# A change to a kernel

A Trainium2 kernel in Tile for eight cores. Each change is traced through the code before it is run; then its result is given, and at the end why.

## The inputs

From the reference program:

~~~python
D_MODEL = 1024
BATCH = 1
SEQ = 512
DEPTH = 2
GRID_W = 64
CTX_LEN = 256
EPS = 1e-6
N_HEADS = 8
N_KV_HEADS = 2
GQA_GROUP = N_HEADS // N_KV_HEADS
HEAD_DIM = 64
AXIS_DIM = HEAD_DIM // 2
ATT_W = N_HEADS * HEAD_DIM
KV_W = N_KV_HEADS * HEAD_DIM
ATT_SCALE = HEAD_DIM ** -0.5
ROPE_THETA = 10000.0
Q_BLOCK = 128
SC_W = 512
CONV_K = 3
HY_W = 512
HY_ORDER = 2
HY_BANDS = 16
HY_EMB = 1 + 2 * HY_BANDS
HY_FH = 64
HY_FAST_DECAY = 0.3
HY_SLOW_DECAY = 1.5
HY_DECAY_TARGET = 1e-2
PEER_HEADS = 8
PEER_NKEYS = 128
PEER_N = PEER_NKEYS * PEER_NKEYS
PEER_DK = 128
PEER_TOPK = 16
PEER_CHUNK = 128
Q0 = 0
K0 = Q0 + ATT_W
V0 = K0 + KV_W
SC0 = V0 + KV_W
HY0 = SC0 + 3 * SC_W
GT0 = HY0 + (HY_ORDER + 1) * HY_W
IN_W = GT0 + 3 * D_MODEL
kernel_name = 'hybrid_attn_conv_hyena_peer_dit'
~~~

The reference program's inputs, by name, type and shape, before any split over the cores:

~~~text
x: bfloat16 [1, 512, 1024]
c: bfloat16 [1, 1024]
ctx: bfloat16 [1, 256, 1024]
c_ctx: bfloat16 [1024]
w_mod: bfloat16 [2, 1024, 6144]
b_mod: bfloat16 [2, 6144]
g_norm1: bfloat16 [2, 1024]
g_norm2: bfloat16 [2, 1024]
w_in: bfloat16 [2, 1024, 6912]
q_gain: bfloat16 [2, 64]
k_gain: bfloat16 [2, 64]
sc_conv_w: bfloat16 [2, 3, 512]
hy_conv_w: bfloat16 [2, 3, 1536]
hy_conv_b: bfloat16 [2, 1536]
hy_w1: bfloat16 [2, 33, 64]
hy_b1: bfloat16 [2, 64]
hy_f1: bfloat16 [2, 64]
hy_w2: bfloat16 [2, 64, 64]
hy_b2: bfloat16 [2, 64]
hy_f2: bfloat16 [2, 64]
hy_w3: bfloat16 [2, 64, 2048]
hy_decay: bfloat16 [2, 2, 512]
hy_bias: bfloat16 [2, 2, 512]
w_br_att: bfloat16 [2, 512, 1024]
w_br_sc: bfloat16 [2, 512, 1024]
w_br_hy: bfloat16 [2, 512, 1024]
w_out: bfloat16 [2, 1024, 1024]
peer_wq: bfloat16 [2, 1024, 1024]
peer_subkeys: bfloat16 [2, 8, 2, 128, 64]
peer_u: bfloat16 [2, 16384, 1024]
peer_v: bfloat16 [2, 16384, 1024]
g_final: bfloat16 [1024]
~~~

## The kernel

This version passes the check below. Parts that the changes do not touch are left out, as marked.

~~~python
import math
import numpy as np
import concourse.bass as bass
from concourse import mybir
F32 = mybir.dt.float32
F16 = mybir.dt.float16
BF16 = mybir.dt.bfloat16
I32 = mybir.dt.int32
AF = mybir.ActivationFunctionType
OP = mybir.AluOpType
AX = mybir.AxisListType
RG = [list(range(8))]
EPS = 1e-6
ALL = ("core_a", "core_b", "hbm")
Q0, K0, V0, SC0, HY0, GT0 = 0, 512, 640, 768, 2304, 3840
def input_shard_spec():
    return {
        "w_mod": (None, None, ALL),
        "b_mod": (None, ALL),
        "peer_u": (None, ALL, None),
        "peer_v": (None, ALL, None),
        "hy_decay": (None, None, ALL),
        "hy_bias": (None, None, ALL),
        "sc_conv_w": (None, None, ALL),
    }
def _dft(L):
    t = np.arange(L)[:, None].astype(np.float64)
    f = (np.arange(L)[None, :] + 0.5) * (2 * np.pi / (2 * L))
    c, s = np.cos(t * f), -np.sin(t * f)
    tc_n = L // 128
    fw = np.stack([c, s], 1).reshape(tc_n, 128, 2, L).transpose(1, 0, 2, 3)
    iv = np.stack([c.T, s.T], 1).reshape(tc_n, 128, 2, L).transpose(1, 0, 2, 3)
    return np.ascontiguousarray(fw).astype(np.float16), np.ascontiguousarray(iv).astype(np.float16)
def _ztab(L):
    t = np.linspace(0.0, 1.0, L, dtype=np.float32)[:, None]
    w = (2.0 * math.pi * np.arange(L, dtype=np.float32)[:, None] / L).astype(np.float32)
    b = np.linspace(1e-4, 15, 16, dtype=np.float32)[None, :]
    z = np.concatenate([t, np.cos(b * w), -np.sin(b * w)], -1)
    return np.ascontiguousarray(z.T).astype(np.float32)
# ... lines 40 to 53 left out
def kernel(tc, ins, outs):
# ... lines 55 to 57 left out
    V, S, G, T = nc.vector, nc.scalar, nc.gpsimd, nc.tensor
    def exch(dst, src, **kw):
        with tc.collective(replica_groups=RG, shared_outs=[dst], sems=1) as cc:
            (sem,) = cc.sems
            inc = cc.remote_dma_broadcast_einops(dst, src, remote_sem=sem, **kw)
            cc.wait_inc(sem, inc, acquire=[dst])
    class Coll:
        def __init__(self, outs, n=None):
            self.cm = tc.collective(replica_groups=RG, shared_outs=outs, sems=n or len(outs))
            self.cc = self.cm.__enter__()
            self.sems = list(self.cc.sems)
        def send(self, dst, src, **kw):
            sem = self.sems.pop(0)
            inc = self.cc.remote_dma_broadcast_einops(dst, src, remote_sem=sem, **kw)
            self.cc.wait_inc(sem, inc, acquire=[dst])
        def close(self):
            assert not self.sems
            self.cm.__exit__(None, None, None)
    from contextlib import ExitStack
    es = ExitStack()
    perm = es.enter_context(tc.tile_pool(name="perm", bufs=1))
    psum = es.enter_context(tc.tile_pool(name="psum", bufs=1, space=bass.MemoryType.PSUM))
    def ps(shape, dt=F32, bufs=8):
        return psum.tile(shape, dt, tag="ps", bufs=bufs, name="ps", padded_shape=None)
    def rsqrt_ip(pool, x, shape, tag):
        y = pool.tile(shape, F32, name=tag + "y", tag=tag + "y")
        t = pool.tile(shape, F32, name=tag + "t", tag=tag + "t")
        y, t = y[:], t[:]
        V.tensor_scalar(out=y.bitcast(I32), in0=x.bitcast(I32), scalar1=-0.5, scalar2=float(0x5F3759DF),
                        op0=OP.mult, op1=OP.add)
        for it in range(2):
            V.tensor_tensor(out=t, in0=y, in1=y, op=OP.mult)
            V.scalar_tensor_tensor(out=t, in0=t, scalar=-0.5, in1=x, op0=OP.mult, op1=OP.mult)
            V.scalar_tensor_tensor(out=y if it < 1 else x, in0=t, scalar=1.5, in1=y, op0=OP.add, op1=OP.mult)
    epsT = perm.tile([128, 2], F32, name="epsT")
    V.memset(epsT[:], EPS)
    def warm_sqrt(after):
        S.activation(epsT[0:1, 1:2], after, AF.Sqrt)
    def rsqrt_mean(dst, src, count):
        S.activation(dst, src, AF.Sqrt, scale=1.0 / count, bias=epsT[0:dst.shape[0], 0:1])
        V.reciprocal(dst, dst)
    rowh = perm.tile([4, 128], BF16, name="rowh")
    for i, nm in enumerate(("hy_b1", "hy_f1", "hy_b2", "hy_f2")):
        G.dma_start(rowh[i:i + 1, :].rearrange("o (l n) -> o l n", l=2), ins[nm].rearrange("(o l) n -> o l n", o=1))
    ident = perm.tile([128, 128], F32, name="ident")
# ... lines 103 to 105 left out
    identb = perm.tile([128, 128], BF16, name="identb")
    V.tensor_copy(identb[:], ident[:])
    identh = perm.tile([128, 128], F16, name="identh")
    V.tensor_copy(identh[:], ident[:])
    onesh = perm.tile([128, 128], F16, name="onesh")
    V.memset(onesh[:], 1.0)
    onesb = perm.tile([128, 128], BF16, name="onesb")
    V.memset(onesb[:], 1.0)
    rows = perm.tile([52, 128], BF16, name="rows")
# ... lines 115 to 118 left out
    iota128 = perm.tile([96, 128], I32, name="iota128")
    iotaX = perm.tile([128, 128, 8], F16, name="iotaX")
    vecs = perm.tile([128, 60], F32, name="vecs")
    w_in_t, wst = {}, {}
    def load_w_in(l, gate=None):
        t = perm.tile([128, 8, 1024], BF16, tag="w_in", name="w_in")
# ... lines 125 to 137 left out
    def load_wqkv(l, dst):
        for i in range(2):
            nc.sync.dma_start(dst[:, 4 * i:4 * i + 4, :],
                              ins["w_in"][l, 512 * i:512 * i + 512, 0:768].rearrange("(k p) n -> p k n", p=128))
        return dst
    def load_wbr(l):
        t = perm.tile([128, 3, 4, 1024], BF16, tag="wbr", name="wbr")
        for i, br in enumerate(("w_br_att", "w_br_sc", "w_br_hy")):
            nc.sync.dma_start(t[:, i], ins[br][l].rearrange("(p q) d -> p q d", q=4))
        return t
    def load_rows(name, l, tag, dst=None):
        if dst is None:
            dst = perm.tile([128, 8, 1024], BF16, tag=tag, name=tag + "r")
        for i in range(2):
            nc.sync.dma_start(dst[:, 4 * i:4 * i + 4, :],
                              ins[name][l, 512 * i:512 * i + 512, :].rearrange("(k p) d -> p k d", p=128))
        return dst
    modT = [perm.tile([128, 48, 2], F32, name=f"modT{l}") for l in range(2)]
    boot = perm.tile([128, 16384], BF16, tag="uT", name="boot")
    wm0 = boot[:, 0:6144].rearrange("p (k n) -> p k n", k=8)
    att_p = {0: tc.tile_pool(name="att0", bufs=1), 1: tc.tile_pool(name="att1", bufs=1)}
    att0 = att_p[0].__enter__()
    own0 = tc.tile_pool(name="own0", bufs=1)
    own0p = own0.__enter__()
    filt0 = tc.tile_pool(name="filt0", bufs=1)
    fp0 = filt0.__enter__()
    zt = fp0.tile([33, 768], F32, name="zt")
    w3b = fp0.tile([128, 512], BF16, name="w3b")
    V.memset(w3b[:], 0.0)
    crow = perm.tile([16, 128], BF16, name="crow")
# ... lines 168 to 172 left out
    xo = perm.tile([128, 1024], BF16, name="xo", tag="ust")
# ... lines 174 to 178 left out
    cT = perm.tile([128, 8, 4], F16, name="cT")
    th = fp0.tile([16, 128], F32, name="th")
    S.activation(th[:], crow[:], AF.Tanh, scale=0.5)
    S.dma_start(zt[:], nc.inline_tensor(np.concatenate([_ztab(512), _ztab(256)], 1), name="zt")[:, :])
    w1b = fp0.tile([33, 2, 64], BF16, name="w1b")
    S.dma_start(w1b[:], ins["hy_w1"].rearrange("l k n -> k l n"))
    w2b = fp0.tile([128, 128], BF16, name="w2b")
# ... lines 186 to 189 left out
    tneg = fp0.tile([128, 6], F32, name="tneg")
    S.dma_start(tneg[:], nc.inline_tensor(np.ascontiguousarray(-tt), name="tneg")[:, :])
    decb = fp0.tile([128, 2, 2, 64], BF16, name="decb")
    S.dma_start(decb[:], ins["hy_decay"][:, :, :].partition_broadcast(128))
    hbias = perm.tile([128, 2, 2, 64], BF16, name="hbias")
    S.dma_start(hbias[:], ins["hy_bias"][:, :, :].partition_broadcast(128))
    sil = fp0.tile([16, 128], F32, name="sil")
    V.tensor_scalar(out=sil[:], in0=th[:], scalar1=1.0, scalar2=0.5, op0=OP.add, op1=OP.mult)
    V.tensor_tensor(out=sil[:], in0=sil[:], in1=crow[:], op=OP.mult)
# ... lines 199 to 202 left out
    V.tensor_tensor(out=cT[:, :, 2:4], in0=cpv, in1=cT[:, :, 0:2], op=OP.subtract)
    def modulation(l, wm):
        mown = perm.tile([128, 6, 2], F32, name=f"mown{l}")
        mall = perm.tile([128, 8, 12], F32, name=f"mall{l}")
# ... lines 207 to 211 left out
        V.tensor_tensor(out=mown[:], in0=mps[:, :, 0:2],
                        in1=vecs[:, 40 + 6 * l:46 + 6 * l].unsqueeze(2).to_broadcast([128, 6, 2]), op=OP.add)
        V.tensor_tensor(out=mown[:], in0=mown[:], in1=mps[:, :, 2:4], op=OP.add)
        exch(mall[:], mown[:].rearrange("p j c -> p (j c)"), repeat="R p f -> S p R f")
        return mall
    def modulation_end(l, mall):
        m = modT[l]
        V.tensor_copy(m[:].rearrange("p (r j) c -> p r (j c)", r=8), mall[:])
        for base, row in ((8, 8 * l), (32, 16 + 8 * l)):
            sl = m[:, base:base + 8, :]
            V.tensor_scalar(out=sl, in0=sl, scalar1=1.0, scalar2=None, op0=OP.add)
            V.tensor_tensor(out=sl, in0=sl, in1=vecs[:, row:row + 8].unsqueeze(2).to_broadcast([128, 8, 2]),
                            op=OP.mult)
# ... lines 225 to 229 left out
    def expand(pool, l, base, n, name, t=None):
        if t is None:
            t = pool.tile([128, 8, 96], F32, name=name, tag=name)
        V.tensor_copy(t[:, :, 0:64], modT[l][:, base:base + 8, 0:1].to_broadcast([128, 8, 64]))
        if n == 96:
            V.tensor_copy(t[:, :, 64:96], modT[l][:, base:base + 8, 1:2].to_broadcast([128, 8, 32]))
        return t
    w1f = fp0.tile([33, 128], F32, name="w1f")
    V.tensor_copy(w1f[:], w1b[:].rearrange("p l n -> p (l n)"))
    w2f = fp0.tile([128, 128], F32, name="w2f")
    V.tensor_copy(w2f[:], w2b[:])
    ff = fp0.tile([128, 4], F32, name="ff")
    for i in range(2):
        V.tensor_scalar(out=ff[:, 2 * i:2 * i + 1], in0=vecs[:, 53 + 2 * i:54 + 2 * i], scalar1=1.0 / (2 * math.pi),
                        scalar2=None, op0=OP.mult)
        V.tensor_tensor(out=ff[:, 2 * i + 1:2 * i + 2], in0=vecs[:, 52 + 2 * i:53 + 2 * i],
                        in1=ff[:, 2 * i:2 * i + 1], op=OP.mult)
    adec = fp0.tile([128, 2, 2, 64], F32, name="adec")
# ... lines 248 to 250 left out
    def const_after(pool, value, src, name):
        c = pool.tile([128, 1], F32, name=name)
        n = src.shape[0]
        if n < 128:
            V.memset(c[:], value)
        V.tensor_scalar(out=c[0:n], in0=src, scalar1=0.0, scalar2=value, op0=OP.mult, op1=OP.add)
        return c[:]
    def filter_taps():
        win = fp0.tile([128, 6, 4, 64], F32, name="win")
# ... lines 260 to 263 left out
        M = 12582912.0
        cur, w = zt, w1f
        for st in range(2):
            u = fp0.tile([128, 768], F32, name="u", tag="u")
# ... lines 268 to 273 left out
            kq = fp0.tile([128, 768], F32, name="kq", tag="kq")
            V.tensor_scalar(out=kq[:], in0=u[:], scalar1=order["mcol"] if st else M, scalar2=None, op0=OP.add)
            V.scalar_tensor_tensor(out=u[:], in0=kq[:], scalar=M, in1=u[:], op0=OP.subtract, op1=OP.subtract)
            hs = fp0.tile([128, 768], F16 if st else F32, name="hs", tag=f"hs{st}")
# ... lines 278 to 322 left out
    def filter_dft(l, L, fw):
        nt = L // 128
        K = perm.tile([128, nt, 3, 2, 64], F32, name=f"K{l}_{L}")
        filt[(l, L)] = K
        rn = rns[(l, L)].unsqueeze(1).to_broadcast([128, 2, 128])
        bias = hbias[:, l].rearrange("p o c -> p (o c)").unsqueeze(1).to_broadcast([128, 2, 128])
        for f2 in range(nt // 2):
            pk = ps([128, 2, 2, 128])
            for fi in range(2):
                f = f2 * 2 + fi
                for ri in range(2):
                    for t in range(nt):
                        T.matmul(pk[:, fi, ri], lhsT=fw[:, t, ri, f * 128:(f + 1) * 128], rhs=abs_[(l, L)][:, ri, t],
                                 start=(t == 0), stop=(t == nt - 1))
            Kf = K[:, 2 * f2:2 * f2 + 2].rearrange("p f i o c -> p f i (o c)")
            for i in range(2):
# ... lines 339 to 343 left out
    xT = perm.tile([128, 8, 96], F32, name="xT")
    def rstd_of(pool, src, n, mid=None, fast=True):
        sq = pool.tile([128, 8, 96], BF16, name="sq", tag="sq")
# ... lines 347 to 354 left out
        r = pool.tile([128, 96], F32, name="rs", tag="rs")
# ... lines 356 to 358 left out
        V.tensor_scalar(out=r[:, 0:n], in0=pr[:, 0:n], scalar1=1.0 / 1024, scalar2=EPS, op0=OP.mult, op1=OP.add)
        rsqrt_ip(pool, r[:, 0:n], [128, n], "rq")
        return r
    def load_cw(l):
        cwr = perm.tile([8, 128], BF16, name="cwr", tag="cwr")
        V.memset(cwr[:], 0.0)
        hw, hb, sw = ins["hy_conv_w"], ins["hy_conv_b"], ins["sc_conv_w"]
        nc.sync.dma_start(cwr[0:3, 0:64], hw[l, :, bass.ds(pid * 64, 64)])
        nc.sync.dma_start(cwr[0:3, 64:128], hw[l, :, bass.ds(512 + pid * 64, 64)])
        nc.sync.dma_start(cwr[3:4, 0:64], hb[l:l + 1, bass.ds(pid * 64, 64)])
        nc.sync.dma_start(cwr[3:4, 64:128], hb[l:l + 1, bass.ds(512 + pid * 64, 64)])
        nc.sync.dma_start(cwr[4:7, 0:64], sw[l])
        nc.sync.dma_start(cwr[4:7, 64:128], hw[l, :, bass.ds(1024 + pid * 64, 64)])
        nc.sync.dma_start(cwr[7:8, 64:128], hb[l:l + 1, bass.ds(1024 + pid * 64, 64)])
        return cwr
    def own_qkv(l, pool, coll, dsts, hi, lo, mid=None, between=None):
        gain = pool.tile([96, 2, 64], BF16, name="gain")
        G.dma_start(gain[:, 0, :], ins["q_gain"][l].partition_broadcast(96))
        G.dma_start(gain[:, 1, :], ins["k_gain"][l].partition_broadcast(96))
        rope = (pool.tile([96, 128], F32, name="rope")[:] if l else boot[0:96, 12032:12288].bitcast(F32)).rearrange(
# ... lines 379 to 382 left out
        def tile_at(o, p, sh, dt, name):
            if l:
                return pool.tile([p] + sh, dt, name=name, tag="sqo" if name == "xw" else name)
            m = int(np.prod(sh)) * (2 if dt == F32 else 1)
            v = boot[0:p, o:o + m].bitcast(dt)
            return v.rearrange("p (a b) -> p a b", a=sh[0]) if len(sh) == 2 else v
        cg = pool.tile([96, 2, 64], F32, name="cg")
        V.tensor_tensor(out=cg[:], in0=gain[:], in1=rope[:, 0:1].to_broadcast([96, 2, 64]), op=OP.mult)
        sg = pool.tile([96, 2, 2, 2, 16], F32, name="sg")
        gsw = gain[:].rearrange("p q (h k c) -> p q h k c", h=2, k=2)
# ... lines 393 to 413 left out
        rs = pool.tile([96, 10], F32, name="rso")
        V.reduce_sum(out=rs[:], in_=sq[:].rearrange("p (h c) -> p h c", c=64), axis=AX.X)
        rsqrt_mean(rs[:], rs[:], 64)
        xn = (pool.tile([96, 640], F32, name="xn")[:] if l else boot[0:96, 10752:12032].bitcast(F32)).rearrange(
            "p (h c) -> p h c", c=64)
        V.tensor_tensor(out=xn[:, 0:8], in0=pq[:].rearrange("p (h c) -> p h c", c=64),
                        in1=rs[:, 0:8].unsqueeze(2).to_broadcast([96, 8, 64]), op=OP.mult)
        V.tensor_tensor(out=xn[:, 8:10], in0=pk[:, 0:128].rearrange("p (h c) -> p h c", c=64),
                        in1=rs[:, 8:10].unsqueeze(2).to_broadcast([96, 2, 64]), op=OP.mult)
# ... lines 423 to 426 left out
        xr = (pool.tile([96, 640], F32, name="xr", tag="GT")[:] if l else boot[0:96, 9216:10496].bitcast(F32)).rearrange(
# ... lines 428 to 431 left out
        for q, (a, b) in enumerate(((0, 8), (8, 10))):
            m = b - a
            V.tensor_tensor(out=xr[:, a:b], in0=xn[:, a:b], in1=cg[:, q:q + 1].to_broadcast([96, m, 64]), op=OP.mult)
            for k in range(2):
                V.tensor_tensor(out=xwv[:, a:b, :, k], in0=xnv[:, a:b, :, 1 - k],
                                in1=sg[:, q, :, k].unsqueeze(1).to_broadcast([96, m, 2, 16]), op=OP.mult)
        V.tensor_tensor(out=xr, in0=xr, in1=xw[:], op=OP.add)
        if mid is not None:
            mid()
        split = lo is not None
        kd, kw = (128, 192) if split else (64, 96)
        sL = tile_at(1792, kd, [8, 64], F16, "sL")
        sC = tile_at(2304, kd, [8, 32], F16, "sC") if split else None
        sK = tile_at(2560, kd, [8, kw], F16, "sK")
        if split:
            G.memset(sK[64:128, :, 96:192], 0.0)
        ptk = ps([64, 2, 96])
        for g in range(2):
            T.transpose(ptk[:, g], xr[:, 8 + g], ident[0:96, 0:96])
        ptq = [ps([64, 4, 96]) for _ in range(2)]
        for g in range(2):
            for i in range(4):
                T.transpose(ptq[g][:, i], xr[:, 4 * g + i], ident[0:96, 0:96])
        skv = sK[:].rearrange("p (g i) t -> p g i t", g=2)
        bc = ptk[:].unsqueeze(2).to_broadcast([64, 2, 4, 96])
        if split:
            khl = pool.tile([64, 2, 2, 96], F16, name="khl")
            S.activation(khl[:, 0], ptk[:], AF.Copy)
            V.tensor_tensor(out=khl[:, 1], in0=ptk[:], in1=khl[:, 0], op=OP.subtract)
            kb = [khl[:, i].unsqueeze(2).to_broadcast([64, 2, 4, 96]) for i in range(2)]
            S.activation(skv[0:64, :, :, 0:96], kb[0], AF.Copy)
            V.tensor_copy(skv[0:64, :, :, 96:192], kb[1])
            V.tensor_copy(skv[64:128, :, :, 0:96], kb[0])
        else:
            S.activation(skv[:], bc, AF.Copy)
        qTL, qTC, kk, vv = dsts
        a2a = {"rearrange": "R p S f -> S p R f"}
        coll.send(kk, sK[:], **a2a)
        for g in range(2):
            pt = ptq[g]
            for dst, a, b in ((sL, 0, 64), (sC, 64, 96)):
                if dst is None:
                    continue
                S.activation(dst[0:64, 4 * g:4 * g + 4], pt[:, :, a:b], AF.Copy)
                if split:
                    V.tensor_tensor(out=dst[64:128, 4 * g:4 * g + 4], in0=pt[:, :, a:b],
                                    in1=dst[0:64, 4 * g:4 * g + 4], op=OP.subtract)
        coll.send(qTL, sL[:], **a2a)
        coll.send(vv, vs[:], rearrange="R (q a) S f -> S (R a) q f", sizes={"a": 16})
        if split:
            coll.send(qTC, sC[:], **a2a)
            order["done"] = sC[:, 7, 31:32]
    def open_start(l, apo):
        hall = perm.tile([128, 8, 8, 96], F16, tag="hall", name="hall")
        if l == 0:
            qTL = apo.tile([128, 8, 64], F16, name="qTL", tag="qTL")[:]
            qTC = apo.tile([128, 8, 32], F16, name="qTC", tag="qTC")[:]
            kk = apo.tile([128, 8, 192], F16, name="kk", tag="kk")[:]
            vv = apo.tile([128, 6, 64], F16, name="vv", tag="vv")[:]
            return hall, (qTL, qTC, kk, vv), Coll([hall[:], qTL, qTC, kk, vv])
        d = perm.tile([128, 3072], F16, tag="K0_512", name="dst1")
        qTL = d[0:64, 0:512].rearrange("p (r t) -> p r t", r=8)
        kk = d[0:64, 512:1280].rearrange("p (r t) -> p r t", r=8)
        vv = d[:, 1280:1664].rearrange("p (q t) -> p q t", q=6)
        return hall, (qTL, None, kk, vv), Coll([hall[:], d[:]], 4)
    def mix(l, apo, ap, hall, qkv, dft, cwr, fillers):
        nown = 96 if l == 0 else 64
        wi = w_in_t[l]
        seqs = [("L", 512, 0, 64, 1)] + ([("C", 256, 64, 96, 0)] if l == 0 else [])
        ysend = apo.tile([64, 8, 2, nown], F16, name="ysend", tag="ysend")
        ysenh = apo.tile([64, 8, nown], F16, name="ysenh", tag="ysenh")
        acc = apo.tile([128, 8, nown], F32, name="macc", tag="macc")
        gsend = apo.tile([128, 8, 3, nown], F16, name="gsend", tag="gsend")
        qTL, qTC, kk, vv = qkv
        split = l == 0
        ko = kk.rearrange("p R (h q a) -> p h q R a", h=2 if split else 1, a=16)
        def attn():
            yield from attend([0, 1, 2, 3], [(0, 4), (4, 6)], [0, 1, 2, 3, 4, 5], ysend[:, :, 0, 0:64])
            if l == 0:
                yield from attend([4, 5], [(4, 6)], [4, 5], ysend[:, :, 0, 64:96])
            mstate["coll"].send(yr[:].rearrange("p q b t -> p q (b t)"), ysend[:].rearrange("p s b t -> p s (b t)"),
                                rearrange="R (a q) S f -> S (R a) q f", sizes={"a": 16})
            for _ in range(3):
                yield
            wbr = wbr_t[l]
            for br in range(2):
                for h in range(2):
                    pm = ps([128, 4, nown])
                    for d4 in range(4):
                        for b in range(4):
                            dc = h * 4 + d4
                            T.matmul(pm[:, d4], lhsT=wbr[:, br, b, dc * 128:(dc + 1) * 128], rhs=yr[:, b, br, :],
                                     start=(b == 0), stop=(b == 3))
                    sl = slice(h * 4, h * 4 + 4)
                    gg = gr[:, sl, br, :]
                    if br == 0:
                        V.scalar_tensor_tensor(out=acc[:, sl], in0=gg, scalar=1.0, in1=pm[:], op0=OP.add, op1=OP.mult)
                    else:
                        tmp = ap.tile([128, 4, nown], F32, name="mtm", tag="mtm")
                        V.scalar_tensor_tensor(out=tmp[:], in0=gg, scalar=1.0, in1=pm[:], op0=OP.add, op1=OP.mult)
                        V.tensor_tensor(out=acc[:, sl], in0=acc[:, sl], in1=tmp[:], op=OP.add)
                    yield
        def attend(qtiles, kranges, ktiles, outs_):
            nk = sum(b - a for a, b in kranges) * 128
            nq = len(qtiles) * 128
            pT = ap.tile([128, 6, 512], F16, name="pT", tag="pT", bufs=1)
            def scores(qt):
                q = (qTL.rearrange("p R t -> p (R t)")[:, qt * 128:qt * 128 + 128] if qt < 4 else
                     qTC.rearrange("p R t -> p (R t)")[:, (qt - 4) * 128:(qt - 3) * 128])
                pss = []
                mx = ap.tile([128, 4], F32, name="mx", tag="mx", bufs=3)
                for i, (k0, k1) in enumerate(kranges):
                    kn = (k1 - k0) * 128
                    pp = ps([128, 512])
                    T.matmul(pp[:, 0:kn], lhsT=q, rhs=ko[:, 0, k0:k1], start=True, stop=not split)
                    if split:
                        T.matmul(pp[:, 0:kn], lhsT=q, rhs=ko[:, 1, k0:k1], start=False, stop=True)
                    V.reduce_max(out=mx[:, i:i + 1], in_=pp[:, 0:kn], axis=AX.X)
                    pss.append(pp)
                return pss, mx
            nxt = scores(qtiles[0])
            yield
            for qi, qt in enumerate(qtiles):
                pss, mx = nxt
                if len(kranges) == 2:
                    V.tensor_tensor(out=mx[:, 0:1], in0=mx[:, 0:1], in1=mx[:, 1:2], op=OP.max)
                V.tensor_scalar(out=mx[:, 2:3], in0=mx[:, 0:1], scalar1=-0.125, scalar2=None, op0=OP.mult)
                sm = ap.tile([128, 4], F32, name="sm", tag="sm", bufs=3)
                P = ap.tile([128, 768], F16, name="P", tag="P", bufs=2)
                o = 0
                for i, (k0, k1) in enumerate(kranges):
                    kn = (k1 - k0) * 128
                    S.activation(P[:, o:o + kn], pss[i][:, 0:kn], AF.Exp, bias=mx[:, 2:3], scale=0.125,
                                 accum_out=sm[:, i:i + 1])
                    o += kn
                if qi + 1 < len(qtiles):
                    nxt = scores(qtiles[qi + 1])
                    yield
                if len(kranges) == 2:
                    V.tensor_tensor(out=sm[:, 0:1], in0=sm[:, 0:1], in1=sm[:, 1:2], op=OP.add)
                V.reciprocal(sm[:, 2:3], sm[:, 0:1])
                V.tensor_scalar(out=P[:, 0:nk], in0=P[:, 0:nk], scalar1=sm[:, 2:3], scalar2=None, op0=OP.mult)
                pt = ps([128, 6, 128], F16)
                n = len(ktiles)
                for i in range(n):
                    T.transpose(pt[:, i], P[:, i * 128:(i + 1) * 128], identh[:])
                V.tensor_copy(pT[:, 0:n, qi * 128:(qi + 1) * 128], pt[:, 0:n])
                yield
            po = ps([64, 512])
            for i, kt in enumerate(ktiles):
                T.matmul(po[:, 0:nq], lhsT=vv[:, kt], rhs=pT[:, i, 0:nq], start=(i == 0), stop=(i == len(ktiles) - 1))
            S.activation(outs_, po[:, 0:nq].rearrange("p (s t) -> p s t", s=8), AF.Copy)
        pcw = ps([128, 8], BF16)
        T.transpose(pcw[:], cwr[:], identb[0:8, 0:8])
        cw = ap.tile([128, 8], F32, name="cw", tag="cw")
        V.tensor_copy(cw[:], pcw[:])
        def conv3(dst, src, w):
            S.activation(dst, src, AF.Identity, scale=cw[:, w + 1:w + 2], bias=cw[:, w + 3:w + 4])
            n = dst.shape[1]
            V.scalar_tensor_tensor(out=dst[:, 1:n], in0=src[:, 0:n - 1], scalar=cw[:, w:w + 1], in1=dst[:, 1:n],
                                   op0=OP.mult, op1=OP.add)
            V.scalar_tensor_tensor(out=dst[:, 0:n - 1], in0=src[:, 1:n], scalar=cw[:, w + 2:w + 3],
                                   in1=dst[:, 0:n - 1], op0=OP.mult, op1=OP.add)
        c2s, sc_done = {}, set()
        def tools(nm, N, t0, t1):
            def tl(shape, dt, name, bufs=1):
                return ap.tile(shape, dt, name=name + nm, tag=name + nm, bufs=bufs)
            def proj(c0):
                pp = ps([128, 512])
                for dc in range(8):
                    T.matmul(pp[:, 0:N], lhsT=wi[:, dc, c0:c0 + 128], rhs=hall[:, :, dc, t0:t1],
                             start=(dc == 0), stop=(dc == 7))
                return pp
            return tl, proj
        def shortc(nm, N, t0, t1):
            tl, proj = tools(nm, N, t0, t1)
            yield
            while not mod_sent:
                yield
            p3 = proj(256)
            cg = tl([64, N], F32, "cg")
            S.activation(cg[:], p3[0:64, 0:N], AF.Copy)
            bg = tl([64, N], F32, "bg")
            S.activation(bg[:], p3[64:128, 0:N], AF.Copy)
            p2 = proj(128)
            s2 = tl([128, N], F32, "s2")
            V.tensor_tensor(out=s2[0:64, :], in0=p2[0:64, 0:N], in1=cg[:], op=OP.mult)
            S.activation(s2[64:128, :], p2[64:128, 0:N], AF.Copy)
            c2 = c2s[nm]
            conv3(c2[:], s2[:], 4)
            yield
            V.tensor_tensor(out=ysend[:, :, 1, t0:t1], in0=c2[0:64, :].rearrange("p (s t) -> p s t", s=8),
                            in1=bg[:].rearrange("p (s t) -> p s t", s=8), op=OP.mult)
            while not started:
                yield
            sc_done.add(nm)
            gates_left.pop()
            if not gates_left:
                hall2 = perm.tile([128, 8, 8, nown], F16, tag="hall", name="hall2")
                coll = Coll([gr[:], yr[:], yrh[:], hall2[:]])
                mstate.update(coll=coll, hall=hall2)
                coll.send(gr[:].rearrange("p r b t -> p r (b t)"), gsend[:].rearrange("p s b t -> p s (b t)"),
                          rearrange="R p S f -> S p R f")
        def convs(nm, N, t0, t1):
            nt = N // 128
            fw, iv = dft[N]
            tl, proj = tools(nm, N, t0, t1)
            c2 = c2s[nm] = tl([128, N], F32, "c2")
            pgs = []
            for b in range(3):
                pgs.append(proj(384 + 128 * b))
                if b:
                    yield
            for b in range(3):
                S.activation(gsend[:, :, b, t0:t1], pgs[b][:, 0:N].rearrange("p (s t) -> p s t", s=8), AF.Tanh,
                             scale=0.5)
            yield
            p1 = proj(0)
            c1 = tl([128, N], F32, "c1")
            conv3(c1[:], p1[:, 0:N], 0)
            yield
            while N not in filt_done[l]:
                yield
            K = filt[(l, N)]
            ptv = ps([128, nt, 128])
            for t in range(nt):
                T.transpose(ptv[:, t], c1[:, t * 128:(t + 1) * 128], ident[:])
            nz = 2 if l == 0 else 1
            zin = tl([128, nt, 2, 64], F16, "zin", 2)
            S.activation(zin[:, :, 0], ptv[:, :, 0:64], AF.Copy)
            if nz == 2:
                V.tensor_tensor(out=zin[:, :, 1], in0=ptv[:, :, 0:64], in1=zin[:, :, 0], op=OP.subtract)
            x1 = tl([128, nt, 64], F32, "x1")
            S.activation(x1[:], ptv[:, :, 64:128], AF.Copy)
            yield
            for o in range(2):
                U = ps([128, nt, 2, 64])
                for f in range(nt):
                    for ri in range(2):
                        for t in range(nt):
                            for z in range(nz):
                                T.matmul(U[:, f, ri], lhsT=fw[:, t, ri, f * 128:(f + 1) * 128],
                                         rhs=zin[:, t, z], start=(t == 0 and z == 0),
                                         stop=(t == nt - 1 and z == nz - 1))
                    if f % 2:
                        yield
                Y = tl([128, nt, 2, 128], F16, "Y")
                V.memset(Y[:, :, :, 0:64], 0.0)
                m1 = tl([128, nt, 2, 64], F32, "s2")
                m2 = tl([128, nt, 2, 64], F32, "cg")
                for ri in range(2):
                    V.tensor_tensor(out=m1[:, :, ri], in0=U[:, :, ri], in1=K[:, :, 0, o], op=OP.mult)
                    V.tensor_tensor(out=m2[:, :, ri], in0=U[:, :, 1 - ri], in1=K[:, :, 2 - ri, o], op=OP.mult)
                V.tensor_tensor(out=Y[:, :, :, 64:128], in0=m1[:], in1=m2[:], op=OP.add)
                yield
                if o == 0:
                    py = ps([128, nt, 64])
                    for t in range(nt):
                        for f in range(nt):
                            for ri in range(2):
                                T.matmul(py[:, t], lhsT=iv[:, f, ri, t * 128:(t + 1) * 128], rhs=Y[:, f, ri, 64:128],
                                         start=(f == 0 and ri == 0), stop=(f == nt - 1 and ri == 1))
                    z1 = tl([128, nt, 64], F32, "z1")
                    V.scalar_tensor_tensor(out=z1[:], in0=py[:], scalar=1.0 / N, in1=x1[:],
                                           op0=OP.mult, op1=OP.mult)
                    zin = tl([128, nt, 2, 64], F16, "zin", 2)
                    S.activation(zin[:, :, 0], z1[:], AF.Copy)
                    if nz == 2:
                        V.tensor_tensor(out=zin[:, :, 1], in0=z1[:], in1=zin[:, :, 0], op=OP.subtract)
                    yield
                else:
                    while nm not in sc_done:
                        yield
                    py = ps([128, 512])
                    for f in range(nt):
                        for ri in range(2):
                            T.matmul(py[:, 0:N], lhsT=Y[:, f, ri, :], rhs=iv[:, f, ri, :],
                                     start=(f == 0 and ri == 0), stop=(f == nt - 1 and ri == 1))
                    V.scalar_tensor_tensor(out=ysenh[:, :, t0:t1],
                                           in0=py[64:128, 0:N].rearrange("p (s t) -> p s t", s=8), scalar=1.0 / N,
                                           in1=c2[64:128, :].rearrange("p (s t) -> p s t", s=8),
                                           op0=OP.mult, op1=OP.mult)
        gr = apo.tile([128, 8, 3, nown], F16, name="gr", tag="gr")
        yr = apo.tile([128, 4, 2, nown], F16, name="yr", tag="yr")
        yrh = apo.tile([128, 4, nown], F16, name="yrh", tag="yrh")
        mstate = {}
        gates_left = list(seqs)
        started = []
        cv = [convs(nm, N, t0, t1) for nm, N, t0, t1, _ in seqs]
        sc = [shortc(nm, N, t0, t1) for nm, N, t0, t1, _ in seqs]
        class run:
            @staticmethod
            def early():
                take(cv[0], 1)
            @staticmethod
            def rest(pre=None):
                started.append(1)
                sub = perm.tile([128, 1024], BF16, tag="ust", name="sub")
                nc.sync.dma_start(sub[:].rearrange("p (h q d) -> p h q d", h=8, q=2),
                                  ins["peer_subkeys"][l].rearrange("h p n d -> n h p d"))
                mstate.update(sub=sub)
                def filters():
                    for g in ([pre] if pre is not None else []) + fillers[:-1]:
                        yield from g
                def late_u():
                    while l == 0 and not filt_done[0]:
                        yield
                    gate = qTC if l == 0 else kk
                    ufill = load_u(l, dft["tile"], gate[0:1, 0, 0:1])
                    mstate.update(ufill=ufill)
                    for _ in range(6 if l else 3):
                        yield
                    for _ in range(NU[l]):
                        next(ufill)
                        yield
                for g in cv[1:]:
                    take(g, 3)
                take(cv[0], 3)
                at = attn()
                fg = filters()
                interleave([at, fg, cv[0], at] + cv[1:] + [fg] + sc + fillers[-1:] + [late_u()])
        return run, (ysenh, gr, yrh, acc, mstate)
    def merge(l, ap, ysenh, gr, yrh, acc, mstate):
        n = 96 if l == 0 else 64
        mstate["coll"].send(yrh[:], ysenh[:], rearrange="R (a q) S f -> S (R a) q f", sizes={"a": 16})
        wo = load_rows("w_out", l, "w_in")
        gt1 = expand(ap, l, GT1, n, "gt1x")
        subv = mstate["sub"][:].rearrange("p (h q d) -> p h q d", h=8, q=2)
        ufill = mstate["ufill"]
        take(ufill, 4)
        wbr = wbr_t[l]
        mm = ap.tile([128, 8, n], F16, name="mm", tag="mm")
        for h in range(2):
            pm = ps([128, 4, n])
            for d4 in range(4):
                for b in range(4):
                    dc = h * 4 + d4
                    T.matmul(pm[:, d4], lhsT=wbr[:, 2, b, dc * 128:(dc + 1) * 128], rhs=yrh[:, b, :],
                             start=(b == 0), stop=(b == 3))
            sl = slice(h * 4, h * 4 + 4)
            tmp = ap.tile([128, 4, n], F32, name="mtmp", tag="mtmp", bufs=2)
            V.scalar_tensor_tensor(out=tmp[:], in0=gr[:, sl, 2, :], scalar=1.0, in1=pm[:], op0=OP.add, op1=OP.mult)
            V.tensor_tensor(out=mm[:, sl], in0=acc[:, sl], in1=tmp[:], op=OP.add)
        wq_t[l] = perm.tile([128, 12288], BF16, tag="wbr", name="wqt")
        load_rows("peer_wq", l, None, wq_t[l][:, 0:8192].rearrange("p (k n) -> p k n", k=8))
        sbd = wq_t[l][:, 8192:10240].rearrange("p (h n) -> p h n", h=8)
        V.memset(sbd, 0.0)
        pst = ps([128, 8, 128], BF16)
        for h in range(8):
            T.transpose(pst[:, h], subv[:, h].rearrange("p a d -> p (a d)"), identb[:])
        V.tensor_copy(sbd[0:64, :, 0:128], pst[0:64])
        V.tensor_copy(sbd[64:128, :, 128:256], pst[64:128])
        pos = [ps([128, 4, n]) for _ in range(2)]
        for h in range(2):
            for d4 in range(4):
                for k in range(8):
                    dc = h * 4 + d4
                    T.matmul(pos[h][:, d4], lhsT=wo[:, k, dc * 128:(dc + 1) * 128], rhs=mm[:, k, :],
                             start=(k == 0), stop=(k == 7))
        for h in range(2):
            sl = slice(h * 4, h * 4 + 4)
            tmp = ap.tile([128, 4, n], F32, name="mtmp", tag="mtmp", bufs=2)
            V.scalar_tensor_tensor(out=tmp[:], in0=pos[h][:], scalar=0.5, in1=gt1[:, sl, 0:n],
                                   op0=OP.mult, op1=OP.mult)
            V.tensor_tensor(out=xT[:, sl, 0:n], in0=xT[:, sl, 0:n], in1=tmp[:], op=OP.add)
        take(ufill, 3)
        return ufill
    def norm_mod(pool, l, sc, sh, n, name, hilo=False, nt_=None):
        if nt_ is None:
            nt_ = pool.tile([128, 3, 8, 96], F32, name="ntmp", tag="GT")
        a = expand(pool, l, sc, n, name + "a", nt_[:, 0])
        b = expand(pool, l, sh, n, name + "b", nt_[:, 1])
        t = nt_[:, 2]
        r = rstd_of(pool, xT[:, :, 0:n], n, lambda: V.tensor_tensor(
            out=t[:, :, 0:n], in0=xT[:, :, 0:n], in1=a[:, :, 0:n], op=OP.mult))
        V.tensor_tensor(out=t[:, :, 0:n], in0=t[:, :, 0:n], in1=r[:, 0:n].unsqueeze(1).to_broadcast([128, 8, n]),
                        op=OP.mult)
        h = pool.tile([128, 8, n], F16, name=name, tag=name)
        if not hilo:
            V.tensor_tensor(out=h[:], in0=t[:, :, 0:n], in1=b[:, :, 0:n], op=OP.add)
            return h
        lo = pool.tile([128, 8, n], F16, name=name + "lo", tag=name + "lo")
        V.tensor_tensor(out=t[:, :, 0:n], in0=t[:, :, 0:n], in1=b[:, :, 0:n], op=OP.add)
        V.tensor_copy(h[:], t[:, :, 0:n])
        V.tensor_tensor(out=lo[:], in0=t[:, :, 0:n], in1=h[:], op=OP.subtract)
        return h, lo
    uT_t, v_t = {}, {}
    NU = {0: 6, 1: 8}
    def load_u(l, st, gate):
        offs = [1024 * i for i in range(6)] + ([14336, 15360] if l else []) + \
            [6144 + 1024 * i for i in range(8 if l else 10)]
        stb = st[:].bitcast(BF16)
        def ld(j, k):
            nc.sync.dma_start(stb[:, offs[j]:offs[j] + 1024 * k].rearrange("p (j d) -> p j d", j=k),
                              ins["peer_u"][l, j * 128:(j + k) * 128, :].rearrange("(j p) d -> p j d", p=128))
        for j in range(0, NU[l], 2):
            G.tensor_copy(stb[0:1, offs[j]:offs[j] + 1], gate)
            ld(j, 2)
        def gen():
            uT = perm.tile([128, 8, 2048], BF16, tag="uT", name="uT")
            uT_t[l] = uT
            for j in range(16):
                if j == NU[l]:
                    for jj in range(j, 16, 2):
                        ld(jj, 2)
                pt = ps([128, 8, 128], BF16)
                for dc in range(8):
                    T.transpose(pt[:, dc], stb[:, offs[j] + dc * 128:offs[j] + (dc + 1) * 128], identb[:])
                if j % 3 == 2:
                    V.tensor_copy(uT[:, :, j * 128:(j + 1) * 128], pt[:])
                else:
                    S.activation(uT[:, :, j * 128:(j + 1) * 128], pt[:], AF.Copy)
                yield
        return gen()
    def load_v(l, gate):
        v = perm.tile([128, 16, 1024], BF16, tag="vt", name="vt")
        for jj in range(4):
            G.tensor_copy(v[0:1, jj * 4, 0:1], gate)
            nc.sync.dma_start(v[:, jj * 4:jj * 4 + 4, :],
                              ins["peer_v"][l, jj * 512:(jj + 1) * 512, :].rearrange("(j p) d -> p j d", p=128))
        v_t[l] = v
    def take(gen, k):
        for _ in range(k):
            next(gen, None)
    def interleave(gens):
        gens = list(gens)
        while gens:
            for g in list(gens):
                try:
                    next(g)
                except StopIteration:
                    gens.remove(g)
    def peer(l, ufill, mstate):
        n = 96 if l == 0 else 64
        hn = n // 4
        with tc.tile_pool(name=f"peer{l}", bufs=1) as pp:
            h2 = norm_mod(pp, l, SC2, SH2, n, "h2")
            hall = mstate["hall"]
            mstate["coll"].send(hall[:].rearrange("p r k t -> p r (k t)"), h2[:].rearrange("p k t -> p (k t)"),
                                repeat="R p f -> S p R f")
            mstate["coll"].close()
            take(ufill, 3)
            wqt = wq_t[l]
            wq = wqt[:, 0:8192].rearrange("p (k n) -> p k n", k=8)
            pw = perm.tile([128, 8192], BF16, tag="w_in", name="pw")
            scr = pp.tile([128, 6144], F32, name="scr", tag="GT")
            sbd = wqt[:, 8192:10240].rearrange("p (h n) -> p h n", h=8)
            qs = pp.tile([128, 8, n], F16, name="qs")
            pqs = [ps([128, 4, n]) for _ in range(2)]
            for h in range(8):
                for k in range(8):
                    T.matmul(pqs[h // 4][:, h % 4], lhsT=wq[:, k, h * 128:(h + 1) * 128], rhs=h2[:, k, :],
                             start=(k == 0), stop=(k == 7))
            for i in range(2):
                S.activation(qs[:, i * 4:i * 4 + 4], pqs[i][:], AF.Copy)
            take(ufill, 16)
            load_v(l, hall[0:1, 0, 0, 0:1])
            emb = scr[0:n, 0:2048]
            for hp in range(4):
                psc = ps([128, 512])
                for i in range(2):
                    h = hp * 2 + i
                    T.matmul(psc[0:n, i * 256:(i + 1) * 256], lhsT=qs[:, h, :], rhs=sbd[:, h, :], start=True, stop=True)
                V.scalar_tensor_tensor(
                    out=emb[:, hp * 512:(hp + 1) * 512].bitcast(I32).rearrange("p (a b) -> p a b", a=4),
                    in0=psc[0:n, :].bitcast(I32).rearrange("p (a b) -> p a b", a=4), scalar=-128,
                    in1=iota128[0:n, :].unsqueeze(1).to_broadcast([n, 4, 128]), op0=OP.bitwise_and, op1=OP.bitwise_or)
            vals = scr[0:n, 2048:2304].rearrange("p (s k) -> p s k", s=16)
            for s_ in range(16):
                e = emb[:, s_ * 128:(s_ + 1) * 128]
                V.max(out=vals[:, s_, 0:8], in_=e)
                V.match_replace(out=e, in_to_replace=vals[:, s_, 0:8], in_values=e, imm_value=-3.0e38)
                V.max(out=vals[:, s_, 8:16], in_=e)
            vflat = scr[0:n, 2048:2304]
            W1 = scr[0:n, 2304:2560].bitcast(I32).rearrange("p (k h a) -> p k h a", k=2, h=8)
            W2 = scr[0:n, 2560:2816].bitcast(I32).rearrange("p (k h a) -> p k h a", k=2, h=8)
            vhp = vals.rearrange("p (h q) a -> p h q a", q=2)
            vI = vflat.bitcast(I32).rearrange("p (h q a) -> p h q a", h=8, q=2)
            V.tensor_scalar(out=W1[:, 1], in0=vI[:, :, 0], scalar1=127, scalar2=7, op0=OP.bitwise_and,
                            op1=OP.logical_shift_left)
            V.tensor_scalar(out=W2[:, 1], in0=vI[:, :, 1], scalar1=127, scalar2=None, op0=OP.bitwise_and)
            d = scr[0:n, 2816:3072].rearrange("p (s k) -> p s k", s=16)
            V.tensor_tensor(out=d, in0=vals, in1=vals[:, :, 0:1].to_broadcast([n, 16, 16]), op=OP.subtract)
            dv = d.rearrange("p (h q) a -> p h q a", q=2)
            D = scr[0:n, 3072:3080]
            Di = scr[0:n, 3080:3088]
            V.tensor_tensor(out=D, in0=dv[:, :, 0, 15], in1=dv[:, :, 1, 15], op=OP.add)
            V.tensor_scalar(out=D, in0=D, scalar1=-1.0 / 32000, scalar2=1e-30, op0=OP.mult, op1=OP.max)
            V.reciprocal(Di, D)
            V.tensor_tensor(out=d, in0=d.rearrange("p (h q) a -> p h (q a)", q=2),
                            in1=Di.unsqueeze(2).to_broadcast([n, 8, 32]), op=OP.mult) if False else \
                V.tensor_tensor(out=dv.rearrange("p h q a -> p h (q a)"), in0=dv.rearrange("p h q a -> p h (q a)"),
                                in1=Di.unsqueeze(2).to_broadcast([n, 8, 32]), op=OP.mult)
            V.tensor_scalar(out=W1[:, 0], in0=dv[:, :, 0], scalar1=32000.0, scalar2=0.0, op0=OP.add, op1=OP.max)
            V.tensor_scalar(out=W2[:, 0], in0=dv[:, :, 1], scalar1=32000.0, scalar2=0.0, op0=OP.add, op1=OP.max)
            cs = scr[0:n, 3088:3888].rearrange("p (k h c) -> p k h c", k=2, h=8)
            cm = cs.rearrange("p k h c -> p (k h) c")
            W1m, W2m = W1.rearrange("p k h a -> p (k h) a"), W2.rearrange("p k h a -> p (k h) a")
            off = 0
# ... lines 931 to 954 left out
            sel = pp.tile([96, 3, 128], F16, name="sel")
# ... lines 956 to 964 left out
            ga = pp.tile([128, 16, 8, n], F16, name="ga")
            def astage():
                for j in range(16):
                    for hf in range(2):
                        pa = ps([128, 4, n])
                        for dc in range(8):
                            T.matmul(pa[:], lhsT=uT[:, dc, j * 128:(j + 1) * 128],
                                     rhs=hall[:, hf * 4:hf * 4 + 4, dc, :], start=(dc == 0), stop=(dc == 7))
                        S.activation(ga[:, j, hf * 4:hf * 4 + 4], pa[:], AF.Gelu)
                        yield
# ... lines 975 to 986 left out
            selT = pp.tile([128, 3, 96], F16, name="selT")
            V.tensor_copy(selT[:, :, 0:n], pse[:, :, 0:n])
            GT = pp.tile([128, 4, 8, 16, hn], F16, name="GT", tag="GT")
            coll = Coll([GT[:]], 4)
            for c in range(4):
                Gs = pw[:, (c % 2) * 3072:(c % 2) * 3072 + 128 * hn].bitcast(F16).rearrange("p (i t) -> p i t", t=hn)
                for b in range(hn // 8):
                    t0 = c * hn + b * 8
                    ab0 = ((c * (hn // 8) + b) % 2) * 2048
                    A_ = wqt[:, 8192 + ab0:8192 + ab0 + 1024].bitcast(F16).rearrange("p (i t) -> p i t", t=8)
                    B_ = wqt[:, 8192 + ab0 + 1024:8192 + ab0 + 2048].bitcast(F16).rearrange("p (i t) -> p i t", t=8)
# ... lines 998 to 1013 left out
            if l == 0:
                load_w_in(1)
                wqkv_t[1] = load_wqkv(1, perm.tile([128, 12288], BF16, tag="wbr", name="wqkv1")[:, 0:6144].rearrange(
# ... lines 1017 to 1021 left out
            fsr = pp.tile([128, 4, 2, 8, 2, n], F16, name="fsr", tag="GT")
            coll = Coll([fsr[:]], 4)
            def reduce_piece(p):
                pf = ps([128, 2, n])
                for r in range(8):
                    T.matmul(pf[:], lhsT=identh[:], rhs=fsr[:, p, 1, r], start=(r == 0), stop=(r == 7))
                sl = slice(p * 2, p * 2 + 2)
                tmp = pp.tile([128, 2, n], F32, name="ptmp", tag="ptmp", bufs=2)
                V.tensor_tensor(out=tmp[:], in0=pf[:], in1=gt2[:, sl, 0:n], op=OP.mult)
                V.tensor_tensor(out=xT[:, sl, 0:n], in0=xT[:, sl, 0:n], in1=tmp[:], op=OP.add)
# ... lines 1032 to 1053 left out
    def dft_tiles(l, t=None):
        if t is None:
            t = perm.tile([128, 16384], F16, tag="vt", name="dftt")
# ... lines 1057 to 1070 left out
    wbr_t, wq_t = {}, {}
    fillers = []
    tail = boot[:, 12288:16384]
    absL = tail[:, 0:2048].bitcast(F16).rearrange("p (i t l c) -> p i t l c", i=2, t=4, c=128)
# ... lines 1075 to 1078 left out
    wb0 = perm.tile([128, 12288], BF16, tag="wbr", name="wm1")
# ... lines 1080 to 1086 left out
    dftt0 = perm.tile([128, 16384], F16, tag="vt", name="dftt")
# ... lines 1088 to 1098 left out
    def open_next(l):
        if l == 0:
            return open_start(1, None)
        yall = perm.tile([64, 8, 1024], BF16, tag="w_in", name="yall")
        return yall, Coll([yall[:]])
    def mod1():
        for _ in range(2):
            yield
        mall = modulation(1, wm1)
        mod_sent.append(1)
        wbr_t[0] = load_wbr(0)
        for _ in range(6):
            yield
        modulation_end(1, mall)
    def gather_h(coll, hall, h):
        coll.send(hall[:].rearrange("p r k t -> p r (k t)"), h.rearrange("p k t -> p (k t)"),
                  repeat="R p f -> S p R f")
    def start_first(apo):
# ... lines 1117 to 1122 left out
        V.tensor_tensor(out=t, in0=xT[:], in1=r0[:].unsqueeze(1).to_broadcast([128, 8, 96]), op=OP.mult)
# ... lines 1124 to 1132 left out
        V.tensor_tensor(out=lo, in0=t, in1=h, op=OP.subtract)
# ... lines 1134 to 1138 left out
        def hook1():
            next(tp)
            filt0.__exit__(None, None, None)
            st["cm"] = tc.tile_pool(name="mix0", bufs=1)
            ap = st["cm"].__enter__()
            fillers = [filter_dft(0, 512, dft0[512][0]), filter_dft(0, 256, dft0[256][0]),
                       filter_dft(1, 512, dft0[512][0]), mod1()]
            st["run"], st["mixed"] = mix(0, apo, ap, hall, dsts, dft0, cwr, fillers)
        def hook2():
            next(tp)
            st["run"].early()
# ... lines 1150 to 1159 left out
    def start_second(apo, ap, dft, cwr, hall, dsts, coll):
        with tc.tile_pool(name="own1", bufs=1) as pool:
            h = norm_mod(pool, 1, SC1, SH1, 96, "h1")
            gather_h(coll, hall, h[:])
            run, mixed = mix(1, apo, ap, hall, dsts, dft, cwr, [])
            own_qkv(1, pool, coll, dsts, h, None, lambda: run.early())
            coll.close()
            wbr_t[1] = load_wbr(1)
        run.rest()
        return mixed
    for l in range(2):
# ... lines 1171 to 1173 left out
        if True:
            if l:
                cwr = load_cw(1)
            if l:
                with tc.tile_pool(name=f"mix{l}", bufs=1) as ap:
                    mixed = start_second(apo, ap, dft, cwr, *nxt)
            else:
                mixed = start_first(apo)
            if l == 0:
                own0.__exit__(None, None, None)
            with tc.tile_pool(name=f"mrg{l}", bufs=1) as ap:
                ufill = merge(l, ap, *mixed)
        att_p[l].__exit__(None, None, None)
        nxt = peer(l, ufill, mixed[-1])
    with tc.tile_pool(name="fin", bufs=1) as fp:
        r = rstd_of(fp, xT[:, :, 0:64], 64)
        yo = fp.tile([128, 8, 64], F32, name="yo")
        V.tensor_tensor(out=yo[:], in0=xT[:, :, 0:64], in1=r[:, 0:64].unsqueeze(1).to_broadcast([128, 8, 64]), op=OP.mult)
        yb = fp.tile([128, 8, 64], BF16, name="yb")
        V.tensor_tensor(out=yb[:], in0=yo[:], in1=vecs[:, 32:40].unsqueeze(2).to_broadcast([128, 8, 64]), op=OP.mult)
# ... lines 1194 to 1196 left out
        yt = fp.tile([64, 1024], BF16, name="yt")
# ... lines 1198 to 1205 left out
~~~

## The check

Each version is built for the chip and then run in the instruction-level simulator with its race detector on. The run must end, and the outputs must be finite and agree with the reference within bounds. A version can fail by a data race, a semaphore race, a deadlock, NaN or inf, wrong values, a read of memory that it has not written, or a refusal by the build. The simulator fills memory that was never written with NaN and refuses most reads of bytes that still belong to an earlier tile. Tile gives a tile its slot at its first write; tiles of one tag take their slots in the order in which the code first writes them, while other ready work may be reordered; a deadlock over slots is found when the kernel is built. The race detector takes semaphore waits and drains, with what follows from them, as order. Queue order serves between TensorE's matmuls and transposes, except in the row-tile case below; on another engine it does not order a compute instruction's write after an earlier compute instruction's read, whatever the distance. It also counts as data races, when nothing orders them, two engines on one PSUM bank and 32-partition quadrant, reads included; two matmuls from different row tiles of one tiling mode into one bank and quadrant; and two Pool instructions in which different Q7 cores both read or both write the same 16 partitions, the cores being counted from each operand's start partition. A wait on an engine's compute instruction covers its earlier compute instructions. Most reads of SBUF or PSUM bytes last written under another tensor's name are refused, padding included.

## Change 1, to the kernel above

~~~diff
--- before.py
+++ after.py
@@ -611,7 +611,7 @@
             p3 = proj(256)
             cg = tl([64, N], F32, "cg")
             S.activation(cg[:], p3[0:64, 0:N], AF.Copy)
-            bg = tl([64, N], F32, "bg")
+            bg = tl([64, N], F16, "bg")
             S.activation(bg[:], p3[64:128, 0:N], AF.Copy)
             p2 = proj(128)
             s2 = tl([128, N], F32, "s2")
@@ -677,12 +677,12 @@
                         yield
                 Y = tl([128, nt, 2, 128], F16, "Y")
                 V.memset(Y[:, :, :, 0:64], 0.0)
-                m1 = tl([128, nt, 2, 64], F32, "s2")
-                m2 = tl([128, nt, 2, 64], F32, "cg")
+                m1 = tl([128, nt, 2, 64], F32, "c1")
+                m2 = ap.tile([128, 4, 2, 64], F32, name="m2", tag="m2")[:, 0:nt]
                 for ri in range(2):
                     V.tensor_tensor(out=m1[:, :, ri], in0=U[:, :, ri], in1=K[:, :, 0, o], op=OP.mult)
                     V.tensor_tensor(out=m2[:, :, ri], in0=U[:, :, 1 - ri], in1=K[:, :, 2 - ri, o], op=OP.mult)
-                V.tensor_tensor(out=Y[:, :, :, 64:128], in0=m1[:], in1=m2[:], op=OP.add)
+                V.tensor_tensor(out=Y[:, :, :, 64:128], in0=m1[:], in1=m2, op=OP.add)
                 yield
                 if o == 0:
                     py = ps([128, nt, 64])
@@ -749,7 +749,10 @@
                 take(cv[0], 3)
                 at = attn()
                 fg = filters()
-                interleave([at, fg, cv[0], at] + cv[1:] + [fg] + sc + fillers[-1:] + [late_u()])
+                if l:
+                    interleave([cv[0], at, at] + sc + [late_u()])
+                else:
+                    interleave([at, fg, cv[0], at] + cv[1:] + [fg] + sc + fillers[-1:] + [late_u()])
         return run, (ysenh, gr, yrh, acc, mstate)
     def merge(l, ap, ysenh, gr, yrh, acc, mstate):
         n = 96 if l == 0 else 64
~~~

### Trace

1. Hunks in order.
 - `bg` goes from F32 to F16: tag `bgL`/`bgC`, shape [64, N], ScalarE writer, VectorE reader.
 - `m1` moves from tag `s2` to tag `c1`, both suffixed by `nm`, shape [128, nt, 2, 64] F32.
 - `m2` leaves tag `cg` for a new tag `m2`, not suffixed, a [128, 4, 2, 64] F32 tile sliced `[:, 0:nt]`. The `Y` sum drops `[:]` on `m2`.
 - In `rest`, layer 1 gets the list `[cv[0], at, at] + sc + [late_u()]`; layer 0 keeps the old list.

2. `bg`. The writer is `S.activation(bg[:], p3[64:128, 0:N], AF.Copy)`, from PSUM into SBUF. An F16 output in SBUF is legal; the 4-byte rule of the Trainium skill's PSUM page applies to writes into PSUM only. The reader is the `tensor_tensor` into `ysend[:, :, 1, t0:t1]` with `c2[0:64]` F32 and `bg` F16. Both inputs start at partition 0, so the quadrant hazard is absent. Does the rounding matter? The product is stored in F16 anyway, so one more F16 rounding of about 5e-4 relative is added to a branch already at that precision. That is not a visible change of value.

3. `m1` in tag `c1`, one slot. Could `m1` overwrite a live `c1`? `c1` is written by `conv3(c1[:], p1[:, 0:N], 0)` and read by the `conv3` updates and by `T.transpose(ptv[:, t], c1[:, ...], ident[:])`. Nothing later reads it: `x1` and `zin` are copies out of `ptv`. The first write of `m1` comes after all of these in code, and Tile makes it wait for the release of `c1`. The transposes do not depend on `m1`, so there is no cycle. At o = 1 the second `m1` waits for the first `Y` sum, which is also earlier. Sizes for L: `c1` 512 x 4 = 2048 B, `m1` 4 x 2 x 64 x 4 = 2048 B. For C both are 1024 B. The slot does not grow.

4. `m2`, one slot for both sequences. In layer 0 the L and C generators alternate. Can one hold the slot while the other needs it? From the first write of `m2` (ri = 0) through ri = 1 to the read in the `Y` sum there is no `yield`, so each tile's whole life is contiguous in code. L fills 4 of 4 rows, C fills rows 0 to 1 of 4. The read of `m2` for C covers exactly `[:, 0:2]` with both ri, all written under that tile. The unwritten rows 2 to 3 are never read. Slicing already gave an access pattern, so `m2[:, :, ri]` and `in1=m2` are well formed. `U` is the only PSUM input of each product, `K` being in SBUF.

5. Tags left behind. `s2` and `cg` now serve only `shortc`: `s2` is [128, N], `cg` is [64, N]. Each is written and read in full inside one generator step. The reads `s2[:]` in `conv3` follow writes of both partition halves, 0:64 by VectorE and 64:128 by ScalarE. Removing `m1` and `m2` from these tags only removes waits.

6. Space. In mix0 `bg` saves 1024 + 512 B and `m2` costs 2048 B: net +512 B. In mix1 the figures are -1024 and +2048: net +1024 B. Summing the printed tiles gives roughly 206 KiB at both layers against about 208 KiB usable. The perm, own0 and own1 tiles in left-out lines prevent an exact byte sum. This stays a risk that the printed lines cannot settle.

7. New list at layer 1: what was dropped? `fillers` is `[]` and `pre` is None (`start_second` calls `run.rest()`), so `fg` yields nothing. `cv[1:]` is empty because `seqs` has only L. `fillers[-1:]` is empty. Thus the only real change is that `cv[0]` precedes the first `at`.

8. Does `at` reach `mstate["coll"]` too soon? For four query tiles `attend` yields 1 + 2 + 2 + 2 + 1 = 8 times, so the send is on the ninth `next`. At two per round that is round 5. `shortc` yields once after `tools`, passes `mod_sent` (set in layer 0), projects and yields in round 2, and in round 3 writes `ysend`, passes `started`, pops `gates_left` and opens `coll`. Round 3 precedes round 5, and `ysend[:, :, 1]` is written before the send.

9. Does `cv[0]` deliver what others need? `early` takes one step and sets `c2s`; `rest` takes three, ending after `conv3(c1...)`. `gsend` is therefore full for all b before round 3. Round 1 does `ptv`, rounds 2 and 3 `U`, round 4 `Y`, round 5 `z1`, rounds 6 and 7 `U`, round 8 `Y`, round 9 `ysenh`. `sc_done` was set in round 3, so no endless loop arises. `merge` sends `ysenh` afterwards.

10. PSUM slots, 8 of tag `ps`. Over a yield `at` keeps two score tiles, since Exp reads the old pair before `scores` of the next. `cv[0]` keeps one `U`. `shortc` adds two inside a step, `late_u` one. At most five live tiles, so no slot deadlock. Each fits one 2 KiB bank: `U` is 4 x 2 x 64 x 4 = 2048 B.

11. `interleave` with `at` twice: after the end, the first `remove` takes one entry and the second `next` raises again and takes the other. `late_u` steps through `ufill` 8 times; the loads at j == 8 come with the ninth, in `merge`, after the convolution's last matmul in code. The first loads use offsets 0 to 6143 and from 14336, and any overlap with tables is ordered by Tile.

12. Weighing: no fault was found in order, values or slots. The riskiest new access is `m1` over the bytes of `c1`, closed by the transposes into `ptv` being the last readers and standing earlier in code. The remaining doubt is the half to one KiB of SBUF growth near the limit. A pass is expected.

Verdict before the run: it passes the check (chance of passing: 81 in 100).

### Result

The version passed the check.

## Why change 1 passed

A near version was refused by the build:

~~~text
ValueError: Not enough space for pool "mix0" with 40.71875 kb per partition, max_allocated=0 in MemoryType.SB. There was 35.625 kb per partition left
Pool allocated at kernel.py:1265
~~~

From that version to this one:

~~~diff
--- before.py
+++ after.py
@@ -612,5 +612,5 @@
             cg = tl([64, N], F32, "cg")
             S.activation(cg[:], p3[0:64, 0:N], AF.Copy)
-            bg = tl([64, N], F32, "bg")
+            bg = tl([64, N], F16, "bg")
             S.activation(bg[:], p3[64:128, 0:N], AF.Copy)
             p2 = proj(128)
@@ -678,10 +678,10 @@
                 Y = tl([128, nt, 2, 128], F16, "Y")
                 V.memset(Y[:, :, :, 0:64], 0.0)
-                m1 = tl([128, nt, 2, 64], F32, "m1")
-                m2 = tl([128, nt, 2, 64], F32, "m2")
+                m1 = tl([128, nt, 2, 64], F32, "c1")
+                m2 = ap.tile([128, 4, 2, 64], F32, name="m2", tag="m2")[:, 0:nt]
                 for ri in range(2):
                     V.tensor_tensor(out=m1[:, :, ri], in0=U[:, :, ri], in1=K[:, :, 0, o], op=OP.mult)
                     V.tensor_tensor(out=m2[:, :, ri], in0=U[:, :, 1 - ri], in1=K[:, :, 2 - ri, o], op=OP.mult)
-                V.tensor_tensor(out=Y[:, :, :, 64:128], in0=m1[:], in1=m2[:], op=OP.add)
+                V.tensor_tensor(out=Y[:, :, :, 64:128], in0=m1[:], in1=m2, op=OP.add)
                 yield
                 if o == 0:
~~~

The change could most easily have broken on SBUF space in pool "mix0". The near version gave `m1` and `m2` tags of their own per sequence and kept `bg` in F32; the build refused it, needing 40.71875 KiB with 35.625 KiB left, 5216 B too much.

Three edits separate the versions:
- `bg` in F16 saves 1024 + 512 = 1536 B.
- `m1` in tag `c1` saves 2048 + 1024 = 3072 B.
- The shared `m2` tag drops C's own 1024 B.

Together that is 5632 B. By subtraction the pool needs 35.21875 KiB and 416 B remain (not a printed figure). The rule of the tile pools is that tiles of one tag share slots sized to the largest tile; the message gives only the totals.

Sharing is sound. `c1` is last read by `T.transpose(ptv[:, t], c1[:, ...], ident[:])`, which precedes the first write of `m1` in code. `m2` is written and consumed with no `yield` between, so sequences L and C never interleave inside its life, and `[:, 0:nt]` reads only rows just written. The layer 1 list drops only empty generators and moves `cv[0]` ahead of the first `at`, and `shortc` opens `coll` in round 3, before `attn` sends in round 5.

On a chip. No chip run of this version is shown, and a pass in the simulator leaves that open.

The trace in hindsight. Steps 3, 4 and 8 closed the ordering, sharing and collective risks. The space risk was left open in step 6.

Step 6: "roughly 206 KiB" rests on no sum that can be formed, since other tiles are left out. The message supplies the missing figure, 35.625 KiB of room, and the pool needs 35.21875 KiB. Its +512 B for mix0 is right. The room for mix1 is not printed, so its +1024 B is settled by the pass alone.

Step 11: "any overlap with tables is ordered by Tile" is false as a closure. `late_u` issues its loads in round 1, before the `U` matmuls of round 2, so an overlap would replace the tables first. What protects them is `offs`: the early loads leave columns 6144 to 14335 free, 8192 in all, matching 4096 for `fw` plus 4096 for `iv`. Their placement in `dft_tiles` is left out; the pass supports it.

To carry over. When scratch tiles in a nearly full pool change tag or dtype, add the bytes per tag against the room left, then check that the tag's earlier tile has its last reader before the new first write in code.
